# A change to a kernel

A Trainium2 kernel in raw Bass. Each change is traced through the code before it is run; then its result is given, and at the end why.

## The inputs

From the reference program:

~~~python
D_MODEL = 2048
BATCH = 1
SEQ = 256
DEPTH = 1
DEC_BATCH = 1
DEC_SEQ = 32
PAST_LEN = 256
CHUNK = 64
Q_BLOCK = 128
ROPE_THETA = 500000.0
EPS = 1e-6
A_HEADS = 8
A_KV_HEADS = 2
A_HEAD_DIM = 128
A_ROT = A_HEAD_DIM // 4
A_WIDTH = A_HEADS * A_HEAD_DIM
IDX_HEADS = 16
IDX_DIM = 64
IDX_ROT = IDX_DIM // 4
TOPK_MAX = 256
B_HEADS = 8
Q_LORA = 512
KV_LORA = 512
NOPE_DIM = 128
ROPE_DIM = 64
V_DIM = 128
B_WIDTH = B_HEADS * V_DIM
SPLIT_SIZES = (A_WIDTH, A_KV_HEADS * A_HEAD_DIM, A_KV_HEADS * A_HEAD_DIM, A_WIDTH,
               IDX_HEADS * IDX_DIM, IDX_DIM, IDX_HEADS,
               Q_LORA, KV_LORA, ROPE_DIM, B_WIDTH, 2 * D_MODEL)
PROJ_WIDTH = sum(SPLIT_SIZES)
kernel_name = 'dsa_mla_gated_hybrid_stream_step'
_drawn_inputs = setup_inputs
def setup_inputs(seed: int = 0) -> dict:
    key = jax.random.key(seed)
    ks = jax.random.split(key, 20)
    f32 = jnp.float32
    nrm = lambda k, shape, s: jax.random.normal(k, shape, f32) * s
    return {
        'x_prompt': nrm(ks[0], (BATCH, SEQ, D_MODEL), 1.0),
        'x_sample': nrm(ks[1], (DEC_BATCH, DEC_SEQ, D_MODEL), 1.0),
        'cache_a_k': nrm(ks[2], (DEPTH, DEC_BATCH, PAST_LEN, A_KV_HEADS, A_HEAD_DIM), 1.0),
        'cache_a_v': nrm(ks[3], (DEPTH, DEC_BATCH, PAST_LEN, A_KV_HEADS, A_HEAD_DIM), 1.0),
        'cache_idx_k': nrm(ks[4], (DEPTH, DEC_BATCH, PAST_LEN, IDX_DIM), 1.0),
        'cache_mla_ckv': nrm(ks[5], (DEPTH, DEC_BATCH, PAST_LEN, KV_LORA), 1.0),
        'cache_mla_krope': nrm(ks[6], (DEPTH, DEC_BATCH, PAST_LEN, ROPE_DIM), 1.0),
        'norm_g': 1.0 + nrm(ks[7], (DEPTH, D_MODEL), 0.01),
        'w_in': nrm(ks[8], (DEPTH, D_MODEL, PROJ_WIDTH), D_MODEL ** -0.5),
        'w_uq': nrm(ks[9], (DEPTH, Q_LORA, B_HEADS, NOPE_DIM + ROPE_DIM), Q_LORA ** -0.5),
        'q_norm_g': 1.0 + nrm(ks[10], (DEPTH, Q_LORA), 0.01),
        'kv_norm_g': 1.0 + nrm(ks[11], (DEPTH, KV_LORA), 0.01),
        'w_uk': nrm(ks[12], (DEPTH, KV_LORA, B_HEADS, NOPE_DIM), KV_LORA ** -0.5),
        'w_uv': nrm(ks[13], (DEPTH, KV_LORA, B_HEADS, V_DIM), KV_LORA ** -0.5),
        'w_o_a': nrm(ks[14], (DEPTH, A_WIDTH, D_MODEL), A_WIDTH ** -0.5),
        'w_o_b': nrm(ks[15], (DEPTH, B_WIDTH, D_MODEL), B_WIDTH ** -0.5),
        'w_out': nrm(ks[16], (DEPTH, D_MODEL, D_MODEL), D_MODEL ** -0.5),
        'final_g': 1.0 + nrm(ks[17], (D_MODEL,), 0.01),
    }
def setup_inputs(seed=0):
    import zlib
    import numpy as np
    out = dict(_drawn_inputs(seed))
    spreads = {}
    factors = {'cache_mla_krope': 3.687,
     'norm_g': 5.558,
     'q_norm_g': 8.0,
     'kv_norm_g': 5.511,
     'final_g': 5.651}
    for name, (base, spread) in spreads.items():
        noise = np.random.default_rng([zlib.crc32(name.encode()), seed]).standard_normal(out[name].shape)
        drawn = base * np.exp(spread * noise) if base else spread * noise
        out[name] = __import__('jax').numpy.asarray(drawn.astype(out[name].dtype))
    for name, factor in factors.items():
        out[name] = (out[name] * factor).astype(out[name].dtype)
    return out
~~~

## The kernel

This version passes the check below. Parts that the changes do not touch are left out, as marked.

~~~python
from contextlib import ExitStack
import numpy as np
import concourse.bass as bass
from concourse import mybir
F32 = mybir.dt.float32
F32R = mybir.dt.float32r
ALU = mybir.AluOpType
ACT = mybir.ActivationFunctionType
AX_X = mybir.AxisListType.X
P = 128
D_MODEL = 2048
SEQ, DEC, PAST = 256, 32, 256
NTOK = DEC + SEQ
NKEY = PAST + NTOK
# ... lines 15 to 17 left out
A_HEADS, A_KV, A_DIM = 8, 2, 128
GRP = A_HEADS // A_KV
IDX_HEADS, IDX_DIM = 16, 64
B_HEADS, NOPE, ROPE = 8, 128, 64
LORA = 512
KD = D_MODEL // P
KL = LORA // P
KH = KD // 2
# ... lines 26 to 28 left out
TAKEN = -3e38
A_SCALE = A_DIM ** -0.5
B_SCALE = (NOPE + ROPE) ** -0.5
COL_AQ, COL_AK, COL_AV, COL_AGATE, COL_IQ, COL_IK, COL_IW, COL_CQ, COL_CKV, COL_KR, COL_BGATE, COL_MG, PROJ = (
    0, 1024, 1280, 1536, 2560, 3584, 3648, 3664, 4176, 4688, 4752, 5776, 9872)
# ... lines 34 to 53 stand in the diff
    def add(self, ins):
        ins.then_inc(self.sem, 1)
# ... lines 56 to 60 left out
        self.it, self.per, self.start = it, per, self.n
    def leave(self, turns):
        assert self.n - self.start == self.per, (self.n - self.start, self.per)
        self.n, self.it = self.start + self.per * turns, None
def attention_units():
# ... lines 66 to 68 left out
        units += [("A", kind, h) for h in range(GRP * g, GRP * g + GRP) for kind in (1, 2)]
    for g in range(2):
# ... lines 71 to 76 stand in the diff
KEY_TILES = [[(0, P, 0), (P, P, 1), (2 * P, DEC, 2)], [(0, P, 3)], [(0, P, 3), (P, P, 4)]]
V_TILES = [0, P, NEW, PROMPT, PROMPT + P]
# ... lines 79 to 83 left out
def hybrid_layer(nc, d):
# ... lines 85 to 94 left out
    with ctx:
        def sem(name):
            return ctx.enter_context(nc.semaphore(name))
        def at(name, shape, offset, dtype=F32):
            t = nc.alloc_sbuf_tensor_at(name, shape, dtype, offset=offset)
            end = offset + 4 * int(np.prod(shape[1:]))
            assert end <= nc.sbuf_usable_end, (name, end)
            return t, end
        def row(start, *parts):
            made = []
            for name, shape, *dtype in parts:
                t, start = at(name, shape, start, *dtype)
# ... lines 107 to 160 stand in the diff
        raw_landed = [sem(f"raw_landed{i}") for i in range(RAW)]
        hi_done, lo_done, step_done = sem("hi_done"), sem("lo_done"), sem("step_done")
        pair_read, stage_used = sem("pair_read"), sem("stage_used")
        x_landed = [sem(f"x_landed{i}") for i in range(3)]
        consts_landed, past_landed, va_landed = sem("consts_landed"), sem("past_landed"), sem("va_landed")
        ckv_past_landed, res_landed, fg_landed = sem("ckv_past_landed"), sem("res_landed"), sem("fg_landed")
        ss_done, var_done, root_done, xn_done = (sem(n) for n in ("ss_done", "var_done", "root_done", "xn_done"))
        xt_ready, xhi_done, xlo_done = sem("xt_ready"), sem("xhi_done"), sem("xlo_done")
        small_copied, roped, tr_ready, tr_copied = (sem(n) for n in ("small_copied", "roped", "tr_ready", "tr_copied"))
        iw_scaled = sem("iw_scaled")
        idx_ready, relu_done, idx_added = sem("idx_ready"), sem("relu_done"), sem("idx_added")
        lora_copied, sq_done, sumsq_ready, lat_var_done, lat_root_done, lat_normed = (
            sem(n) for n in ("lora_copied", "sq_done", "sumsq_ready", "lat_var_done", "lat_root_done", "lat_normed"))
# ... lines 174 to 179 stand in the diff
        pt_ready, pt_copied, o_ready, o_copied = (sem(n) for n in ("pt_ready", "pt_copied", "o_ready", "o_copied"))
        bias_done = sem("bias_done")
        uq_ready, uq_copied, q_roped = sem("uq_ready"), sem("uq_copied"), sem("q_roped")
        uk_ready, uk_copied, uv_ready, uv_copied = (sem(n) for n in ("uk_ready", "uk_copied", "uv_ready", "uv_copied"))
        gate_copied, gate_used, mg_exp, mg_done = (sem(n) for n in ("gate_copied", "gate_used", "mg_exp", "mg_done"))
        y_ready, y_read, m_done = sem("y_ready"), sem("y_read"), sem("m_done")
        hT_copied, ht_ready, h_added, h_squared, h_ready = (
# ... lines 187 to 189 left out
        kv_out, ckv_out, y_out = sem("kv_out"), sem("ckv_out"), sem("y_out")
        block = ctx.enter_context(nc.Block())
        def landed(step, it=0):
            return 16 * (step // RAW + 1) + (16 if step % RAW < 2 else 0) + 16 * it
        @block.sync
        def _(sp):
# ... lines 196 to 203 left out
            def load_w_in(group, turns, col):
                with sp.Fori(0, turns) as it:
                    for j in range(4):
                        load(steps_of(group) + j, w_in[:, KH * (j % 2):KH * (j % 2) + KH,
                                                       bass.ds(it * 512 + (col + 256 * (j // 2)), 256)], it)
            for half in range(2):
                dst = raw[:, half, :].rearrange("p (k n) -> p k n", k=KH)
                for m, col in enumerate((COL_IK, COL_KR)):
                    sp.dma_start(dst[:, :, m * P:(m + 1) * P],
                                 w_in[:, KH * half:KH * half + KH, col:col + P]).then_inc(raw_landed[half], 16)
            for j in range(8):
                col = COL_IQ + 256 * (j // 2)
# ... lines 216 to 228 stand in the diff
                for j in range(4):
                    w = (w_oa, w_ob)[j % 2]
                    load(STEP_Y + j, w[:, :, bass.ds(it * 512 + 256 * (j // 2), 256)], it)
            with sp.Fori(0, 4) as it:
# ... lines 233 to 240 stand in the diff
        @block.gpsimd
        def _(pool):
            pool.memset(ones[:], 1.0).then_inc(ones_set, 1)
            pool.dma_start(ident[:], d["ident"]).then_inc(consts_landed, 16)
            pool.dma_start(norm_g[:], d["norm_g"]).then_inc(consts_landed, 16)
# ... lines 246 to 278 left out
        def _(pe):
            def three(out, hi, lo, x_h, x_l, first, last):
                nc.tensor.matmul(out, hi, x_h, start=first, stop=False)
                nc.tensor.matmul(out, hi, x_l, start=False, stop=False)
                return nc.tensor.matmul(out, lo, x_h, start=False, stop=last)
# ... lines 284 to 298 stand in the diff
                for half in range(2):
                    half_group(steps_of(group) + half, group, half, x_hi, x_lo, it)
            def w_in_groups(group, turns):
                with pe.Fori(0, turns) as it:
                    for j in range(2):
                        w_in_group(group + j, it)
# ... lines 305 to 344 left out
            for u, (tt, heads) in enumerate(IDX_UNITS):
# ... lines 346 to 348 left out
                for i, h in enumerate(heads):
                    last = nc.tensor.matmul(ps[0:n, 4 + u % 4, i * nk:(i + 1) * nk], iq_t[:, h // 2, t0:t0 + n],
                                            ik_t[:, h % 2, k0:k0 + nk], start=True, stop=True)
                last.then_inc(idx_ready, 1)
# ... lines 353 to 358 stand in the diff
                    last = nc.tensor.matmul(ps[:, 4 + b, 0:NTOK], ones[:], sq_z[:, b, k, :],
                                            start=k == 0, stop=k == KL - 1)
                last.then_inc(sumsq_ready, 1)
            pe.wait_ge(ckv_past_landed, 16)
            for b in range(2):
                for k in range(2):
                    for t in range(2):
# ... lines 366 to 373 stand in the diff
                last.then_inc(tok_ready, 1)
            def scores(u):
# ... lines 376 to 388 left out
                last.then_inc(scores_ready, 1)
            def turn_probs(u):
# ... lines 391 to 396 stand in the diff
            def values(u):
                branch, kind, h = UNITS[u]
                pe.wait_ge(pt_copied, u + 1)
                if u >= 1:
                    pe.wait_ge(o_copied, u)
# ... lines 402 to 407 stand in the diff
                            v = vb[0:nk, t, hh * P:(hh + 1) * P]
                        else:
                            g = h if kind == 0 else h // GRP
                            v = va_past[:, t, g * P:(g + 1) * P] if t < 2 else \
                                kv_tok[0:nk, t - 2, (2 + g) * P:(3 + g) * P]
                        last = nc.tensor.matmul(ps[:, 7, width * i:width * (i + 1)], v,
# ... lines 414 to 422 stand in the diff
                    if u > first:
# ... lines 424 to 433 stand in the diff
                hi, lo = weights(step, KL)
                for i in range(3):
# ... lines 436 to 438 left out
                    for k in range(KL):
                        cols = slice(i * P, (i + 1) * P)
# ... lines 441 to 463 left out
            for n in range(10):
# ... lines 465 to 471 left out
                hi, lo = weights(step, KL)
# ... lines 473 to 478 left out
                last.then_inc(uv_ready, 1)
                if w == 4:
                    pe.wait_ge(uv_ready, n + 1)
                    pe.sem_inc(step_done, 1)
# ... lines 483 to 490 stand in the diff
                if isinstance(it, int) and group == 0:
                    pe.wait_ge(pair_read, G_END)
                else:
                    pe.wait_ge(y_read, 2 * group + b - 1 + 4 * it)
                hi, lo = weights(step, KH)
                for m in range(2):
                    for k in range(KH):
                        cols = slice(m * P, (m + 1) * P)
# ... lines 499 to 506 stand in the diff
                    branch_out(STEP_Y + j, j // 2, j % 2, it)
            def out_group(j, it=0):
                for half in range(2):
                    step = STEP_OUT + 2 * j + half
# ... lines 511 to 534 left out
        def _(act):
            def split_hi(step, it=0):
                act.wait_ge(raw_landed[step % RAW], landed(step, it))
                if step >= 2:
                    act.wait_ge(step_done, step - 1 + RAW * it)
                n = 1536 if STEP_UQ <= step < STEP_UK else 2048
                nc.scalar.copy(w_hi[:, step % 2, 0:n], raw[:, step % RAW, 0:n]).then_inc(hi_done, 1)
            def group_ready(group, it=0):
                act.wait_ge(step_done, steps_of(group) + 2 + RAW * it)
# ... lines 544 to 599 left out
            for u, (tt, heads) in enumerate(IDX_UNITS):
                act.wait_ge(idx_ready, u + 1)
                if u >= 4:
                    act.wait_ge(idx_added, u - 3)
                n, width = TOK[tt][1], KEYS[tt][1] * len(heads)
# ... lines 605 to 611 stand in the diff
                nc.scalar.copy(lat_tiles[:, 2 * (g - G_CQ):2 * (g - G_CQ) + 2, :], pair(g)).then_inc(pair_read, 1)
                if g % 2 == 0:
                    b = (g - G_CQ) // 2
                    act.wait_ge(pair_read, g + 1)
                    nc.scalar.activation(sq_z[:, b, :, :], lora_z[:, b, :, :], ACT.Square).then_inc(sq_done, 1)
            for b in range(2):
                act.wait_ge(past_lat_ready, b + 1)
                if b == 0:
                    act.wait_ge(idx_added, len(IDX_UNITS))
                nc.scalar.copy(ckv_hi[:, 2 * b:2 * b + 2, 0:PAST],
# ... lines 622 to 631 stand in the diff
            def exponentials(u):
                branch, kind, _ = UNITS[u]
                nk = KEYS[kind][1]
# ... lines 635 to 640 stand in the diff
                                     accum_out=sum_p[:, u % 2:u % 2 + 1]).then_inc(p_ready, 1)
            def copy_turned(u):
                act.wait_ge(pt_ready, u + 1)
# ... lines 644 to 649 stand in the diff
                if full < len(tiles):
# ... lines 651 to 663 stand in the diff
                split_hi(STEP_UQ + 2 + j)
                for i in range(3):
# ... lines 666 to 674 left out
            for h in range(B_HEADS):
                act.wait_ge(uk_ready, h + 1)
                nc.scalar.copy(kb_t[:, h, :].rearrange("p (a t) -> p a t", a=2),
                               ps[:, 2 * (h % 2):2 * (h % 2) + 2, 0:NKEY // 2]).then_inc(uk_copied, 1)
# ... lines 679 to 686 stand in the diff
            def merge_exp(group, it=0):
                group_ready(group, it)
                gate_stage_free(group, it)
                nc.scalar.activation(gate_e[:, group % 2, :, :], pair(group), ACT.Exp,
                                     scale=-1.0).then_inc(pair_read, 1)
            for half in range(2):
# ... lines 693 to 699 stand in the diff
                    merge_exp(G_MG + j - 1, it)
# ... lines 701 to 703 left out
            def gate_exp(group, it=0):
# ... lines 705 to 707 left out
                nc.scalar.activation(gate_e[:, group % 2, :, :], pair(group), ACT.Exp,
                                     scale=-1.0).then_inc(pair_read, 1)
# ... lines 710 to 725 left out
            def to_h_stage(j):
# ... lines 727 to 729 left out
                nc.scalar.copy(h_stage[:, j % 2, :, :], pair(j)).then_inc(hT_copied, 1)
            def squares(j):
                act.wait_ge(h_added, j + 1)
# ... lines 733 to 739 stand in the diff
            act.wait_ge(m_done, 8)
# ... lines 741 to 748 left out
            squares(6)
# ... lines 750 to 755 stand in the diff
            def settled(ins):
                dve.wait_ge(dve_self, own.add(ins))
            def split_lo(step, it=0):
                dve.wait_ge(hi_done, step + 1 + RAW * it)
                n = 1536 if STEP_UQ <= step < STEP_UK else 2048
                nc.vector.tensor_tensor(w_lo[:, step % 2, 0:n], raw[:, step % RAW, 0:n],
                                        w_hi[:, step % 2, 0:n].bitcast(F32), ALU.subtract).then_inc(lo_done, 1)
            def refine(r, v, t):
                settled(nc.vector.tensor_tensor(t, r, r, ALU.mult))
                settled(nc.vector.tensor_tensor(t, t, v, ALU.mult))
                settled(nc.vector.tensor_scalar(t, t, -0.5, 1.5, ALU.mult, ALU.add))
                settled(nc.vector.tensor_tensor(r, r, t, ALU.mult))
            nc.vector.memset(ss[:], 1.0).then_inc(ss_cleared, 1)
            dve.wait_ge(ss_done, 3)
# ... lines 770 to 776 stand in the diff
            split_lo(0)
# ... lines 778 to 836 left out
            for u, (tt, heads) in enumerate(IDX_UNITS):
                dve.wait_ge(relu_done, u + 1)
                n, nk = TOK[tt][1], KEYS[tt][1]
                for i, h in enumerate(heads):
# ... lines 841 to 845 left out
                    else:
                        ins = nc.vector.scalar_tensor_tensor(out=s, in0=r, scalar=w, in1=s, op0=ALU.mult, op1=ALU.add)
# ... lines 848 to 858 left out
            def selection(tt):
                n, nk = TOK[tt][1], KEYS[tt][1]
                w = work[0:n, tt, 0:nk]
                settled(nc.vector.tensor_tensor(w, w, score[0:n, tt, 0:nk], ALU.not_equal))
                settled(nc.vector.tensor_scalar(w, w, -1.0, -NEG, ALU.add, ALU.mult))
            rounds = [(1, r) for r in range(TOPK_PROMPT // 8)] + [(2, r) for r in range(TOPK_PROMPT // 8)] \
                + [(0, r) for r in range(TOPK_SAMPLE // 8)]
            n_steps = STEP_UQ - STEP_CQ
            for i in range(n_steps):
                split_lo(STEP_CQ + 2 + i)
                for tt, r in rounds[i * len(rounds) // n_steps:(i + 1) * len(rounds) // n_steps]:
                    take_eight(tt, r)
# ... lines 871 to 878 left out
            for b in range(2):
                dve.wait_ge(past_lat_hi, b + 1)
                cols = slice(2 * b, 2 * b + 2)
                nc.vector.tensor_tensor(ckv_lo[:, cols, 0:PAST], ps[:, 6 + b, :].rearrange("p (k t) -> p k t", k=2),
                                        ckv_hi[:, cols, 0:PAST].bitcast(F32), ALU.subtract).then_inc(past_lat_lo, 1)
# ... lines 884 to 889 stand in the diff
                                                   scalar=lora_g[:, b, k:k + 1], in1=lat_r[:, b, :], op0=ALU.mult,
                                                   op1=ALU.mult).then_inc(lat_normed, 1)
            dve.wait_ge(lat_normed, 2 * KL)
            dve.wait_ge(lat_hi, 1)
            nc.vector.tensor_tensor(cq_lo[:], lora_z[:, 0, :, :], cq_hi[:].bitcast(F32), ALU.subtract).then_inc(lat_lo, 1)
# ... lines 895 to 900 stand in the diff
                dve.wait_ge(scores_ready, u + 1)
                if branch == "A":
                    nc.vector.tensor_tensor_reduce(out=masked[:, i, 0:nk], in0=ps[:, bank, 0:nk], in1=work[:, kind, 0:nk],
                                                   scale=1.0, scalar=TAKEN, op0=ALU.add, op1=ALU.max,
# ... lines 905 to 910 left out
                nc.vector.tensor_scalar(neg_mx[:, i:i + 1], mx[:, i:i + 1], -(A_SCALE if branch == "A" else B_SCALE),
# ... lines 912 to 917 stand in the diff
                                        ALU.mult).then_inc(pn_ready, 1)
            def copy_out(u):
                branch, kind, h = UNITS[u]
                t0, n = TOK[kind]
# ... lines 922 to 925 left out
                                                ps[:, 7, 0:P].rearrange("p (h t) -> p h t", h=4))
# ... lines 927 to 942 stand in the diff
            shape = [P, 4, NTOK]
            settled(nc.vector.tensor_tensor(qr_z[:], qr_z[:], table(4, shape), ALU.mult))
            settled(nc.vector.tensor_tensor(qr_swap[:], qr_swap[:], table(5, shape), ALU.mult))
            nc.vector.tensor_tensor(qr_t[:], qr_z[:], qr_swap[:], ALU.add).then_inc(q_roped, 1)
# ... lines 947 to 949 left out
            dve.wait_ge(ckv_out, 48)
            for n in range(10):
                dve.wait_ge(uv_ready, n + 1)
# ... lines 953 to 977 stand in the diff
            def gated(group, it=0):
                dve.wait_ge(pair_read, group + 1 + 2 * it)
# ... lines 980 to 1030 left out
            split_lo(STEP_OUT)
            merge_b(7)
# ... lines 1033 to 1063 stand in the diff
    for kind, (width, rot) in enumerate(((A_DIM, A_DIM // 4), (IDX_DIM, IDX_DIM // 4), (ROPE, ROPE))):
        half = rot // 2
# ... lines 1066 to 1105 left out
~~~

## The check

Each version is built for the chip and then run in the instruction-level simulator with its race detector on. The run must end, and the outputs must be finite and agree with the reference within bounds. A version can fail by a data race, a semaphore race, a deadlock, NaN or inf, wrong values, a read of memory that it has not written, or a refusal by the build. The simulator fills memory that was never written with NaN and refuses most reads of bytes that still belong to an earlier tile. The race detector takes semaphore waits and drains, with what follows from them, as order. Queue order serves between TensorE's matmuls and transposes, except in the row-tile case below; on another engine it does not order a compute instruction's write after an earlier compute instruction's read, whatever the distance. It also counts as data races, when nothing orders them, two engines on one PSUM bank and 32-partition quadrant, reads included; two matmuls from different row tiles of one tiling mode into one bank and quadrant; and two Pool instructions in which different Q7 cores both read or both write the same 16 partitions, the cores being counted from each operand's start partition. A wait on an engine's compute instruction covers its earlier compute instructions. Most reads of SBUF or PSUM bytes last written under another tensor's name are refused, padding included.

## Change 1, to the kernel above

~~~diff
--- before.py
+++ after.py
@@ -34,20 +34,25 @@
 TOK = [(0, DEC), (DEC, P), (DEC + P, P)]
 NEW = PAST
 PROMPT = PAST + DEC
+DVE_LAST, ACT_LAST = (1, 0), 2
 RAW = 4
-G_SMALL, G_IQ, G_AQ, G_AK, G_AV, G_CQ, G_MG, G_GATE, G_END = 0, 1, 5, 9, 10, 11, 15, 31, 39
+G_SMALL, G_IQ, G_AQ, G_AK, G_AV, G_CQ, G_FILL_A, G_FILL_B, G_MG, G_GATE, G_END = 0, 1, 5, 9, 10, 11, 15, 19, 23, 31, 39
 STEP_CQ = 2 * G_CQ
-STEP_UQ = 2 * G_MG
+STEP_FILL_A = 2 * G_FILL_A
+STEP_UQ = 2 * G_FILL_B
 STEP_UK = STEP_UQ + 4
 STEP_UV = STEP_UK + 2
-STEP_MG = STEP_UV + 2
-STEP_GATE = STEP_MG + 32
+STEP_FILL_B = STEP_UV + 2
+LATE = STEP_FILL_B - STEP_UQ
+STEP_MG = STEP_FILL_B + 8
+STEP_GATE = STEP_MG + 16
 STEP_Y = STEP_GATE + 16
 STEP_OUT = STEP_Y + 16
-STEP_END = STEP_OUT + 16
-LATE = STEP_MG - STEP_UQ
 def steps_of(group):
-    return 2 * group + (LATE if group >= G_MG else 0)
+    return 2 * group + (LATE if group >= G_FILL_B else 0)
+def merge_tile(group):
+    return {G_FILL_A: 8, G_FILL_B: 0, G_MG: 16}[max(g for g in (G_FILL_A, G_FILL_B, G_MG) if g <= group)] \
+        + 2 * (group - max(g for g in (G_FILL_A, G_FILL_B, G_MG) if g <= group))
 class Tally:
     def __init__(self, sem):
         self.sem, self.n, self.it, self.per = sem, 0, None, 0
@@ -71,6 +76,10 @@
         units.append(("B", 0, g))
         units += [("B", kind, h) for h in range(4 * g, 4 * g + 4) for kind in (1, 2)]
     return units
+PIECES = 16
+def pieces(turn, turns, filled):
+    left = PIECES - filled
+    return range(filled + turn * left // turns, filled + (turn + 1) * left // turns) if turn >= 0 else ()
 UNITS = attention_units()
 N_A = sum(u[0] == "A" for u in UNITS)
 KEYS = [(0, PAST + DEC), (PROMPT, P), (PROMPT, 2 * P)]
@@ -107,54 +116,60 @@
                 start = -(-start // 32) * 32
                 made.append(t)
             return (*made, start)
-        (x_hi, x_lo, raw, w_hi, w_lo, ident, ones, rope_tab, norm_g, lora_g, ss, var, root, rstd, newton,
+        (x_hi, x_lo, raw, w_hi, w_lo, ident, ones, rope_tab, norm_g, lora_g, ss, var, root, rstd,
          mx, neg_mx, sum_p, inv_p, o_base) = row(
             -(-nc.sbuf_base // 64) * 64,
             ("x_hi", [P, KD, NTOK], F32R), ("x_lo", [P, KD, NTOK], F32R), ("raw", [P, RAW, 2048]),
             ("w_hi", [P, 2, 2048], F32R), ("w_lo", [P, 2, 2048], F32R), ("ident_sb", [P, P]), ("ones", [P, P]),
             ("rope_sb", [P, 6, NTOK]), ("norm_g_sb", [P, KD]), ("lora_g", [P, 2, KL]), ("ss", [P, 4]),
-            ("var", [P, 4]), ("root", [P, 4]), ("rstd", [P, 4]), ("newton", [P, 4]), ("mx", [P, 2]),
+            ("var", [P, 4]), ("root", [P, 4]), ("rstd", [P, 4]), ("mx", [P, 2]),
             ("neg_mx", [P, 2]), ("sum_p", [P, 2]), ("inv_p", [P, 2]))
         o_t, arena = at("o_t", [P, 16, NTOK], o_base)
         sq_z, lat_var, lat_r, lat_t, _ = row(
             o_base, ("sq_z", [P, 2, KL, NTOK]), ("lat_var", [P, 2, NTOK]), ("lat_r", [P, 2, NTOK]),
             ("lat_t", [P, 2, NTOK]))
-        final_g, h_stage, h_sq, h_ss, _ = row(
-            o_base, ("final_g_sb", [P, D_MODEL]), ("h_stage", [P, 2, 2, NTOK]), ("h_sq", [P, 256]),
-            ("h_ss", [P, 3, 8]))
-        kr_t, probs, masked, probs_t, r1 = row(
-            arena, ("kr_t", [P, 2, NKEY]), ("probs", [P, 2, PAST + DEC]), ("masked", [P, 2, PAST + DEC]),
-            ("probs_t", [P, 2, 3, P]))
-        ckv_past, score, s_end = row(arena + 8 * NKEY, ("ckv_past", [P, 2, LORA]), ("score", [P, 3, PAST + DEC]))
-        assert s_end <= r1
-        (aq_t, ka_t, va_past, kv_tok, work, iw_tok, top8, ik_tok, kr_tok, r4) = row(
-            r1, ("aq_t", [P, 8, NTOK]), ("ka_t", [P, A_KV, NKEY]), ("va_past", [P, 2, 256]),
-            ("kv_tok", [P, 3, 512]), ("work", [P, 3, PAST + DEC]),
+        og_lo, _ = at("og_lo", [P, 16, NTOK], o_base, F32R)
+        at_x = arena + 8 * NKEY
+        at_f = at_x + 18432
+        at_y = at_f + 32 * NTOK
+        at_v = at_y + 32 * NTOK + 32 * NKEY + 16 * NTOK
+        kr_t, _ = at("kr_t", [P, 2, NKEY], arena)
+        x_tok, _ = at("x_tok", [P, 3, D_MODEL], at_y)
+        x_sq, _ = at("x_sq", [P, 2, D_MODEL], at_x)
+        probs_a, masked, probs_ta, aq_t, ka_t, va_past, kv_tok, work, at_l = row(
+            at_y, ("probs_a", [P, 2, PAST + DEC]), ("masked", [P, 2, PAST + DEC]), ("probs_ta", [P, 2, 3, P]),
+            ("aq_t", [P, 8, NTOK]), ("ka_t", [P, A_KV, NKEY]), ("va_past", [P, 2, 256]), ("kv_tok", [P, 3, 512]),
+            ("work", [P, 3, PAST + DEC]))
+        cq_hi, cq_lo, ckv_tok, iw_tok, top8, ik_tok, kr_tok, _ = row(
+            at_l, ("cq_hi", [P, KL, NTOK], F32R), ("cq_lo", [P, KL, NTOK], F32R), ("ckv_tok", [P, 3, LORA]),
             ("iw_tok", [P, 3, IDX_HEADS]), ("top8", [P, 2, 8]), ("ik_tok", [P, 3, P]), ("kr_tok", [P, 3, ROPE]))
-        iq_t, r5 = at("iq_t", [P, 8, NTOK], r4)
-        lora_z, _ = at("lora_z", [P, 2, KL, NTOK], r4)
-        (z_stage, z_shuf, z_cos, ik_t, ik_z, kr_swap, relu_ring, k_past, idx_past, kr_past, _) = row(
-            r5, ("z_stage", [P, 2, 2, NTOK]), ("z_shuf", [P, 2, NTOK]), ("z_cos", [P, 2, NTOK]),
-            ("ik_t", [P, 2, NKEY]), ("ik_z", [P, NTOK]), ("kr_swap", [P, NTOK]), ("relu_ring", [P, 4, 512]),
-            ("k_past", [P, 2, 256]), ("idx_past", [P, 2, 2 * IDX_DIM]), ("kr_past", [P, 2, 2 * ROPE]))
-        cq_hi, cq_lo, ckv_tok, r6 = row(
-            r5, ("cq_hi", [P, KL, NTOK], F32R), ("cq_lo", [P, KL, NTOK], F32R), ("ckv_tok", [P, 3, LORA]))
-        qr_z, vb, v_end = row(r4, ("qr_z", [P, 4, NTOK]), ("vb", [P, 5, 1024]))
+        ckv_past, score, s_end = row(at_y, ("ckv_past", [P, 2, LORA]), ("score", [P, 3, PAST + DEC]))
+        relu_ring, _ = at("relu_ring", [P, 4, 512], at_l)
+        k_past, idx_past, kr_past, _ = row(
+            at_l + 32 * NTOK, ("k_past", [P, 2, 256]), ("idx_past", [P, 2, 2 * IDX_DIM]), ("kr_past", [P, 2, 2 * ROPE]))
+        iq_t, _ = at("iq_t", [P, 8, NTOK], at_f)
+        lora_z, _ = at("lora_z", [P, 2, KL, NTOK], at_f)
+        z_stage, z_shuf, z_cos, ik_t, ik_z, kr_swap, _ = row(
+            at_x, ("z_stage", [P, 2, 2, NTOK]), ("z_shuf", [P, 2, NTOK]), ("z_cos", [P, 2, NTOK]),
+            ("ik_t", [P, 2, NKEY]), ("ik_z", [P, NTOK]), ("kr_swap", [P, NTOK]))
+        ckv_hi, ckv_lo, _ = row(at_x, ("ckv_hi", [P, KL, NKEY], F32R), ("ckv_lo", [P, KL, NKEY], F32R))
+        probs_b, probs_tb, p_end = row(at_x, ("probs_b", [P, 2, PAST + DEC]), ("probs_tb", [P, 2, 3, P]))
+        assert p_end <= at_f - 32 * NTOK
+        qn_t, kb_t, qr_z, v_start = row(
+            at_y, ("qn_t", [P, 8, NTOK]), ("kb_t", [P, B_HEADS, NKEY]), ("qr_z", [P, 4, NTOK]))
+        assert v_start == at_v
         qr_t = qr_z
-        qr_swap, _ = at("qr_swap", [P, 4, NTOK], r4 + 16 * NTOK)
-        ckv_hi, ckv_lo, _ = row(
-            max(r6, v_end), ("ckv_hi", [P, KL, NKEY], F32R), ("ckv_lo", [P, KL, NKEY], F32R))
-        qn_t, kb_t, b1 = row(r1, ("qn_t", [P, 8, NTOK]), ("kb_t", [P, B_HEADS, NKEY]))
-        assert b1 <= r4
-        merge_g, og_hi, og_lo, gate_e, gate_x, _ = row(
-            arena, ("merge_g", [P, 32, NTOK]), ("og_hi", [P, 16, NTOK], F32R), ("og_lo", [P, 16, NTOK], F32R),
-            ("gate_e", [P, 2, 2, NTOK]), ("gate_x", [P, 2, 2, NTOK]))
-        y_a, _ = at("y_a", [P, 2, NTOK], o_base)
-        y_b, _ = at("y_b", [P, 2, NTOK], o_base + 8 * NTOK)
+        vb, _ = at("vb", [P, 5, 1024], at_v)
+        qr_swap, _ = at("qr_swap", [P, 4, NTOK], at_l + 32 * NTOK)
+        merge_g, _ = at("merge_g", [P, 32, NTOK], at_f - 32 * NTOK)
+        og_hi, gate_e, gate_x, y_a, y_b, _ = row(
+            at_y + 64 * NTOK, ("og_hi", [P, 16, NTOK], F32R), ("gate_e", [P, 2, 2, NTOK]),
+            ("gate_x", [P, 2, 2, NTOK]), ("y_a", [P, 2, NTOK]), ("y_b", [P, 2, NTOK]))
         m_hi, m_lo = x_hi, x_lo
-        x_tok, _ = at("x_tok", [P, 3, D_MODEL], r1)
-        x_sq, _ = at("x_sq", [P, 2, D_MODEL], r4)
-        h_tok, _ = at("h_tok", [P, 3, D_MODEL], arena)
+        h_tok, _ = at("h_tok", [P, 3, D_MODEL], at_f - 32 * NTOK)
+        final_g, h_stage, h_sum, h_sq, h_ss, _ = row(
+            at_y + 64 * NTOK, ("final_g_sb", [P, D_MODEL]), ("h_stage", [P, 2, 2, NTOK]),
+            ("h_sum", [P, 2, 3, 256]), ("h_sq", [P, 256]), ("h_ss", [P, 3, 8]))
         ps = ctx.enter_context(nc.psum_tensor("ps", [P, 8, 512], F32))
         def pair(n):
             return ps[:, 2 * (n % 2):2 * (n % 2) + 2, 0:NTOK]
@@ -174,6 +189,7 @@
         lat_hi, lat_lo, past_lat_ready, past_lat_hi, past_lat_lo, tok_ready, tok_copied = (
             sem(n) for n in ("lat_hi", "lat_lo", "past_lat_ready", "past_lat_hi", "past_lat_lo", "tok_ready",
                              "tok_copied"))
+        h_weighted, h_rstd, h_ready_act = sem("h_weighted"), sem("h_rstd"), sem("h_ready_act")
         ones_set, ss_cleared, h_cleared = sem("ones_set"), sem("ss_cleared"), sem("h_cleared")
         scores_ready, scores_read, neg_ready, p_ready, pn_ready = (
             sem(n) for n in ("scores_ready", "scores_read", "neg_ready", "p_ready", "pn_ready"))
@@ -216,13 +232,15 @@
                 load(steps_of(G_IQ) + j, w_in[:, KH * (j % 2):KH * (j % 2) + KH, col:col + 256])
             load_w_in(G_AQ, 3, COL_AQ)
             load_w_in(G_CQ, 2, COL_CQ)
+            load_w_in(G_FILL_A, 2, COL_MG + P * merge_tile(G_FILL_A))
             for j in range(4):
                 load(STEP_UQ + j, w_uq[:, :, 384 * j:384 * j + 384], part=slice(0, 4 * 384))
             for j in range(2):
                 load(STEP_UK + j, w_uk[:, :, 512 * j:512 * j + 512])
             for j in range(2):
                 load(STEP_UV + j, w_uv[:, :, 512 * j:512 * j + 512])
-            load_w_in(G_MG, 8, COL_MG)
+            load_w_in(G_FILL_B, 2, COL_MG + P * merge_tile(G_FILL_B))
+            load_w_in(G_MG, 4, COL_MG + P * merge_tile(G_MG))
             load_w_in(G_GATE, 2, COL_AGATE)
             load_w_in(G_GATE + 4, 2, COL_BGATE)
             with sp.Fori(0, 4) as it:
@@ -233,8 +251,12 @@
                 for j in range(4):
                     load(STEP_OUT + j, w_out[:, KH * (j % 2):KH * (j % 2) + KH,
                                              bass.ds(it * 512 + 256 * (j // 2), 256)], it)
-            for tt, (t0, n) in enumerate(TOK):
-                sp.wait_ge(h_ready, tt + 1)
+            for i, tt in enumerate((*DVE_LAST, ACT_LAST)):
+                (t0, n) = TOK[tt]
+                if tt == ACT_LAST:
+                    sp.wait_ge(h_ready_act, 1)
+                else:
+                    sp.wait_ge(h_ready, i + 1)
                 dst = d["y_sample"] if tt == 0 else d["y_prompt"][t0 - DEC:t0 - DEC + n, :]
                 sp.dma_start(dst, h_tok[0:n, tt, :]).then_inc(y_out, 16)
             sp.wait_ge(y_out, 48)
@@ -284,15 +306,26 @@
             def weights(step, k):
                 cols = 1536 if STEP_UQ <= step < STEP_UK else 2048
                 return [w[:, step % 2, 0:cols].rearrange("p (k n) -> p k n", k=k) for w in (w_hi, w_lo)]
+            def half_tile(step, group, half, m, x_h, x_l):
+                hi, lo = weights(step, KH)
+                cols = slice(m * P, (m + 1) * P)
+                for k in range(KH):
+                    last = three(pair(group)[:, m, :], hi[:, k, cols], lo[:, k, cols], x_h[:, KH * half + k, :],
+                                 x_l[:, KH * half + k, :], half == 0 and k == 0, half == 1 and k == KH - 1)
+                return last
             def half_group(step, group, half, x_h, x_l, it=0):
                 pe.wait_ge(lo_done, step + 1 + RAW * it)
-                hi, lo = weights(step, KH)
-                for m in range(2):
-                    for k in range(KH):
-                        cols = slice(m * P, (m + 1) * P)
-                        last = three(pair(group)[:, m, :], hi[:, k, cols], lo[:, k, cols], x_h[:, KH * half + k, :],
-                                     x_l[:, KH * half + k, :], half == 0 and k == 0, half == 1 and k == KH - 1)
-                last.then_inc(step_done, 1)
+                half_tile(step, group, half, 0, x_h, x_l)
+                half_tile(step, group, half, 1, x_h, x_l).then_inc(step_done, 1)
+            def fill(first_group, i):
+                group, half, m = first_group + i // 4, i // 2 % 2, i % 2
+                if i % 4 == 0:
+                    pe.wait_ge(pair_read, group - 1)
+                if m == 0:
+                    pe.wait_ge(lo_done, steps_of(group) + half + 1)
+                last = half_tile(steps_of(group) + half, group, half, m, x_hi, x_lo)
+                if m == 1:
+                    last.then_inc(step_done, 1)
             def w_in_group(group, it=0):
                 if group >= 2:
                     pe.wait_ge(pair_read, group - 1 + 2 * it)
@@ -353,6 +386,7 @@
             w_in_groups(G_CQ, 2)
             pe.wait_ge(ones_set, 1)
             pe.wait_ge(relu_done, len(IDX_UNITS))
+            fill(G_FILL_A, 0)
             for b in range(2):
                 pe.wait_ge(sq_done, b + 1)
                 for k in range(KL):
@@ -366,8 +400,10 @@
                         last = nc.tensor.transpose(ps[:, 6 + b, (2 * k + t) * P:(2 * k + t + 1) * P],
                                                    ckv_past[:, t, (2 * b + k) * P:(2 * b + k + 1) * P], ident[:])
                 last.then_inc(past_lat_ready, 1)
+            for i in range(1, 4):
+                fill(G_FILL_A, i)
             pe.wait_ge(lat_normed, 2 * KL)
-            pe.wait_ge(past_lat_lo, 1)
+            pe.wait_ge(past_lat_lo, 2)
             for tt, (t0, n) in enumerate(TOK):
                 for k in range(KL):
                     last = nc.tensor.transpose(ps[0:n, 4 + tt, k * P:(k + 1) * P], lora_z[:, 1, k, t0:t0 + n], ident[:])
@@ -391,6 +427,7 @@
                 pe.wait_ge(pn_ready, u + 1)
                 if u >= 1:
                     pe.wait_ge(pt_copied, u)
+                probs = (probs_a, probs_b)[u >= N_A]
                 for j, (off, nk, _) in enumerate(KEY_TILES[UNITS[u][1]]):
                     last = nc.tensor.transpose(ps[0:nk, 6, j * P:(j + 1) * P], probs[:, u % 2, off:off + nk], ident[:])
                 last.then_inc(pt_ready, 1)
@@ -402,6 +439,7 @@
                 tiles = KEY_TILES[kind]
                 heads = range(4 * h, 4 * h + 4) if branch == "B" and kind == 0 else [h]
                 width = P // len(heads)
+                probs_t = (probs_ta, probs_tb)[u >= N_A]
                 for i, hh in enumerate(heads):
                     for j, (_, nk, t) in enumerate(tiles):
                         if branch == "B":
@@ -414,9 +452,11 @@
                                                 probs_t[0:nk, u % 2, j, width * i:width * (i + 1)],
                                                 start=j == 0, stop=j == len(tiles) - 1)
                 last.then_inc(o_ready, 1)
-            def attention(first, end):
+            def attention(first, end, group, filled):
                 scores(first)
                 for u in range(first, end):
+                    for i in pieces(u - first, end - first, filled):
+                        fill(group, i)
                     if u + 1 < end:
                         scores(u + 1)
                     turn_probs(u)
@@ -424,10 +464,10 @@
                         values(u - 1)
                 values(end - 1)
             pe.wait_ge(tok_copied, 3)
-            pe.wait_ge(past_lat_lo, 2)
             pe.wait_ge(va_landed, 16)
-            attention(0, N_A)
-            pe.wait_ge(pair_read, G_MG)
+            attention(0, N_A, G_FILL_A, 4)
+            pe.wait_ge(lat_lo, 2)
+            pe.wait_ge(pair_read, G_FILL_B)
             for j in range(4):
                 step = STEP_UQ + j
                 pe.wait_ge(lo_done, step + 1)
@@ -483,8 +523,8 @@
             pe.wait_ge(q_roped, 1)
             pe.wait_ge(uk_copied, B_HEADS)
             pe.wait_ge(uv_copied, 10)
-            attention(N_A, len(UNITS))
-            w_in_groups(G_MG, 8)
+            attention(N_A, len(UNITS), G_FILL_B, 0)
+            w_in_groups(G_MG, 4)
             w_in_groups(G_GATE, 4)
             def branch_out(step, group, b, it=0):
                 pe.wait_ge(lo_done, step + 1 + RAW * it)
@@ -499,8 +539,9 @@
                         last = three(ps[:, 2 * b + m, 0:NTOK], hi[:, k, cols], lo[:, k, cols], og_hi[:, 8 * b + k, :],
                                      og_lo[:, 8 * b + k, :], k == 0, k == KH - 1)
                 last.then_inc(step_done, 1)
-            pe.wait_ge(gate_used, G_END - G_MG)
             for j in range(4):
+                if j < 2:
+                    pe.wait_ge(gate_used, G_END - G_MG - 4 * (1 - j))
                 branch_out(STEP_Y + j, j // 2, j % 2)
             with pe.Fori(0, 3) as it:
                 for j in range(4, 8):
@@ -605,7 +646,7 @@
                 nc.scalar.activation(relu_ring[0:n, u % 4, 0:width], ps[0:n, 4 + u % 4, 0:width], ACT.Relu,
                                      scale=IDX_DIM ** -0.5).then_inc(relu_done, 1)
             lat_tiles = lora_z[:].rearrange("p b k t -> p (b k) t")
-            for g in range(G_CQ, G_MG):
+            for g in range(G_CQ, G_FILL_A):
                 for half in range(2):
                     split_hi(2 * g + 2 + half)
                 group_ready(g)
@@ -622,10 +663,12 @@
                                ps[:, 6 + b, :].rearrange("p (k t) -> p k t", k=2)).then_inc(past_lat_hi, 1)
             act.wait_ge(lat_var_done, 1)
             nc.scalar.activation(lat_t[:], lat_var[:], ACT.Sqrt).then_inc(lat_root_done, 1)
+            split_hi(STEP_FILL_A + 2)
             act.wait_ge(lat_normed, KL)
             nc.scalar.copy(cq_hi[:], lora_z[:, 0, :, :]).then_inc(lat_hi, 1)
             act.wait_ge(lat_normed, 2 * KL)
             nc.scalar.copy(ckv_hi[:, :, NEW:NKEY], lora_z[:, 1, :, :]).then_inc(lat_hi, 1)
+            split_hi(STEP_FILL_A + 3)
             for tt, (_, n) in enumerate(TOK):
                 act.wait_ge(tok_ready, tt + 1)
                 nc.scalar.copy(ckv_tok[0:n, tt, :], ps[0:n, 4 + tt, :]).then_inc(tok_copied, 1)
@@ -635,6 +678,7 @@
                 act.wait_ge(neg_ready, u + 1)
                 if u >= 2:
                     act.wait_ge(pt_ready, u - 1)
+                probs = (probs_a, probs_b)[u >= N_A]
                 src = masked[:, u % 2, 0:nk] if branch == "A" else ps[:, 4 + u % 2, 0:nk]
                 nc.scalar.activation(probs[:, u % 2, 0:nk], src, ACT.Exp, bias=neg_mx[:, u % 2:u % 2 + 1],
                                      scale=A_SCALE if branch == "A" else B_SCALE,
@@ -644,6 +688,7 @@
                 if u >= 2:
                     act.wait_ge(o_ready, u - 1)
                 tiles = KEY_TILES[UNITS[u][1]]
+                probs_t = (probs_ta, probs_tb)[u >= N_A]
                 full = sum(nk == P for _, nk, _ in tiles)
                 last = nc.scalar.copy(probs_t[:, u % 2, 0:full, :],
                                       ps[:, 6, 0:full * P].rearrange("p (j q) -> p j q", j=full))
@@ -651,13 +696,28 @@
                     nk = tiles[full][1]
                     last = nc.scalar.copy(probs_t[0:nk, u % 2, full, :], ps[0:nk, 6, full * P:(full + 1) * P])
                 last.then_inc(pt_copied, 1)
-            def attention(first, end):
+            def fill_exp(group):
+                group_ready(group)
+                t = merge_tile(group)
+                nc.scalar.activation(merge_g[:, t:t + 2, :], pair(group), ACT.Exp, scale=-1.0).then_inc(pair_read, 1)
+            def after(group, i):
+                if i % 2 == 1:
+                    split_hi(steps_of(group) + i // 2 + 2)
+                if i % 4 == 3:
+                    fill_exp(group + i // 4)
+            def attention(first, end, group, filled):
                 exponentials(first)
                 for u in range(first, end):
+                    for i in pieces(u - first - 1, end - first, filled):
+                        after(group, i)
+                    copy_turned(u)
                     if u + 1 < end:
                         exponentials(u + 1)
-                    copy_turned(u)
-            attention(0, N_A)
+                for i in pieces(end - first - 1, end - first, filled):
+                    after(group, i)
+            act.wait_ge(lat_lo, 2)
+            fill_exp(G_FILL_A)
+            attention(0, N_A, G_FILL_A, 4)
             act.wait_ge(kv_out, 12 * 16)
             act.wait_ge(o_ready, N_A)
             for j in range(4):
@@ -679,8 +739,9 @@
                 if h % 4 == 3:
                     split_hi(STEP_UV + h // 4)
             for half in range(2):
-                split_hi(STEP_MG + half)
-            attention(N_A, len(UNITS))
+                split_hi(STEP_FILL_B + half)
+            act.wait_ge(uv_ready, 10)
+            attention(N_A, len(UNITS), G_FILL_B, 0)
             def gate_stage_free(group, it):
                 if not (isinstance(it, int) and group < G_MG + 2):
                     act.wait_ge(gate_used, group - G_MG - 1 + 2 * it)
@@ -693,7 +754,7 @@
                 split_hi(STEP_MG + 2 + half)
             act.wait_ge(o_copied, len(UNITS))
             merge_exp(G_MG)
-            with act.Fori(0, 7) as it:
+            with act.Fori(0, 3) as it:
                 for j in range(2, 4):
                     for half in range(2):
                         split_hi(STEP_MG + 2 * j + half, it)
@@ -733,7 +794,7 @@
                 for tt, (_, n) in enumerate(TOK):
                     if j + tt:
                         act.wait_ge(h_squared, 3 * j + tt)
-                    nc.scalar.activation(h_sq[0:n, :], h_tok[0:n, tt, 256 * j:256 * j + 256], ACT.Square,
+                    nc.scalar.activation(h_sq[0:n, :], h_sum[0:n, j % 2, tt, :], ACT.Square,
                                          accum_out=h_ss[0:n, tt, j:j + 1]).then_inc(h_squared, 1)
             for half in range(2):
                 split_hi(STEP_OUT + half)
@@ -750,6 +811,11 @@
             squares(7)
             act.wait_ge(h_var_done, 1)
             nc.scalar.activation(root[:, 0:3], var[:, 0:3], ACT.Sqrt).then_inc(h_root_done, 1)
+            act.wait_ge(h_rstd, 1)
+            act.wait_ge(h_weighted, 1)
+            n = TOK[ACT_LAST][1]
+            nc.scalar.activation(h_tok[0:n, ACT_LAST, :], h_tok[0:n, ACT_LAST, :], ACT.Copy,
+                                 scale=rstd[0:n, ACT_LAST:ACT_LAST + 1]).then_inc(h_ready_act, 1)
         @block.vector
         def _(dve):
             own = Tally(dve_self)
@@ -770,7 +836,7 @@
             nc.vector.tensor_scalar(var[:, 0:3], ss[:, 0:3], 1.0 / D_MODEL, EPS, ALU.mult, ALU.add).then_inc(var_done, 1)
             dve.wait_ge(root_done, 1)
             settled(nc.vector.reciprocal(rstd[:, 0:3], root[:, 0:3]))
-            refine(rstd[:, 0:3], var[:, 0:3], newton[:, 0:3])
+            refine(rstd[:, 0:3], var[:, 0:3], root[:, 0:3])
             for tt, (_, n) in enumerate(TOK):
                 nc.vector.tensor_scalar(x_tok[0:n, tt, :], x_tok[0:n, tt, :], rstd[0:n, tt:tt + 1], None,
                                         ALU.mult).then_inc(xn_done, 1)
@@ -884,6 +950,7 @@
             dve.wait_ge(lat_root_done, 1)
             settled(nc.vector.reciprocal(lat_r[:], lat_t[:]))
             refine(lat_r[:], lat_var[:], lat_t[:])
+            split_lo(STEP_FILL_A + 2)
             for b in range(2):
                 for k in range(KL):
                     nc.vector.scalar_tensor_tensor(out=lora_z[:, b, k, :], in0=lora_z[:, b, k, :],
@@ -895,6 +962,7 @@
             dve.wait_ge(lat_hi, 2)
             nc.vector.tensor_tensor(ckv_lo[:, :, NEW:NKEY], lora_z[:, 1, :, :], ckv_hi[:, :, NEW:NKEY].bitcast(F32),
                                     ALU.subtract).then_inc(lat_lo, 1)
+            split_lo(STEP_FILL_A + 3)
             def row_max(u):
                 branch, kind, _ = UNITS[u]
                 nk, bank, i = KEYS[kind][1], 4 + u % 2, u % 2
@@ -912,6 +980,7 @@
                                         None, ALU.mult).then_inc(neg_ready, 1)
             def normalise(u):
                 nk, i = KEYS[UNITS[u][1]][1], u % 2
+                probs = (probs_a, probs_b)[u >= N_A]
                 dve.wait_ge(p_ready, u + 1)
                 settled(nc.vector.reciprocal(inv_p[:, i:i + 1], sum_p[:, i:i + 1]))
                 nc.vector.tensor_scalar(probs[:, i, 0:nk], probs[:, i, 0:nk], inv_p[:, i:i + 1], None,
@@ -927,16 +996,35 @@
                 else:
                     ins = nc.vector.tensor_copy(o_t[:, base + h, t0:t0 + n], ps[:, 7, 0:P])
                 ins.then_inc(o_copied, 1)
-            def attention(first, end):
+            def fill_sigmoid(group):
+                dve.wait_ge(pair_read, group + 1)
+                t = merge_tile(group)
+                g = merge_g[:, t:t + 2, :]
+                settled(nc.vector.tensor_scalar(g, g, 1.0, None, ALU.add))
+                settled(nc.vector.reciprocal(g, g))
+            def attention(first, end, group, filled):
                 row_max(first)
                 for u in range(first, end):
+                    normalise(u)
+                    before = [i for i in pieces(u - first - 1, end - first, filled)]
+                    for i in before:
+                        if i % 2 == 1:
+                            split_lo(steps_of(group) + i // 2 + 2)
                     if u + 1 < end:
                         row_max(u + 1)
-                    normalise(u)
                     if u > first:
                         copy_out(u - 1)
+                    for i in before:
+                        if i % 4 == 3:
+                            fill_sigmoid(group + i // 4)
                 copy_out(end - 1)
-            attention(0, N_A)
+                for i in pieces(end - first - 1, end - first, filled):
+                    if i % 2 == 1:
+                        split_lo(steps_of(group) + i // 2 + 2)
+                    if i % 4 == 3:
+                        fill_sigmoid(group + i // 4)
+            fill_sigmoid(G_FILL_A)
+            attention(0, N_A, G_FILL_A, 4)
             for j in range(2, 5):
                 split_lo(STEP_UQ + j)
             dve.wait_ge(uq_copied, 12)
@@ -953,25 +1041,25 @@
                 nc.vector.tensor_copy(vb[:, n % 5, 512 * (n // 5):512 * (n // 5) + 512], ps[:, n % 4, :])\
                     .then_inc(uv_copied, 1)
             for half in range(2):
-                split_lo(STEP_MG + half)
-            attention(N_A, len(UNITS))
+                split_lo(STEP_FILL_B + half)
+            attention(N_A, len(UNITS), G_FILL_B, 0)
             def merge_sigmoid(group, it=0):
                 dve.wait_ge(pair_read, group + 1 + 2 * it)
                 e = gate_e[:, group % 2, :, :]
                 settled(nc.vector.tensor_scalar(e, e, 1.0, None, ALU.add))
                 settled(nc.vector.reciprocal(e, e))
-                nc.vector.tensor_copy(merge_g[:, bass.ds(it * 4 + 2 * (group - G_MG), 2), :], e)\
+                nc.vector.tensor_copy(merge_g[:, bass.ds(it * 4 + merge_tile(group), 2), :], e)\
                     .then_inc(gate_used, 1)
             for half in range(2):
                 split_lo(STEP_MG + 2 + half)
             merge_sigmoid(G_MG)
-            with dve.Fori(0, 7) as it:
+            with dve.Fori(0, 3) as it:
                 own.enter(it, 4)
                 for j in range(2, 4):
                     for half in range(2):
                         split_lo(STEP_MG + 2 * j + half, it)
                     merge_sigmoid(G_MG + j - 1, it)
-            own.leave(7)
+            own.leave(3)
             for half in range(2):
                 split_lo(STEP_GATE + half)
             merge_sigmoid(G_GATE - 1)
@@ -1033,31 +1121,42 @@
             split_lo(STEP_OUT + 1)
             def add_residual(j):
                 dve.wait_ge(ht_ready, j + 1)
+                if j >= 2:
+                    dve.wait_ge(h_squared, 3 * (j - 1))
+                cols = slice(256 * j, 256 * j + 256)
                 for tt, (_, n) in enumerate(TOK):
-                    h = h_tok[0:n, tt, 256 * j:256 * j + 256]
-                    last = nc.vector.tensor_tensor(h, h, ps[0:n, 4 + tt, 0:256], ALU.add)
+                    last = nc.vector.tensor_tensor(h_sum[0:n, j % 2, tt, :], h_tok[0:n, tt, cols],
+                                                   ps[0:n, 4 + tt, 0:256], ALU.add)
                 last.then_inc(h_added, 1)
+                dve.wait_ge(h_added, j + 1)
+                for tt, (_, n) in enumerate(TOK):
+                    last = nc.vector.tensor_tensor(h_tok[0:n, tt, cols], h_sum[0:n, j % 2, tt, :],
+                                                   final_g[0:n, cols], ALU.mult)
+                return last
             for half in range(2):
                 split_lo(STEP_OUT + 2 + half)
             nc.vector.memset(h_ss[:], 1.0).then_inc(h_cleared, 1)
             dve.wait_ge(res_landed, 48)
+            dve.wait_ge(fg_landed, 16)
             for j in range(2, 8):
                 for half in range(2):
                     split_lo(STEP_OUT + 2 * j + half)
                 add_residual(j - 2)
             add_residual(6)
-            add_residual(7)
+            add_residual(7).then_inc(h_weighted, 1)
             dve.wait_ge(h_squared, 24)
             settled(nc.vector.tensor_reduce(ss[:, 0:3], h_ss[:], AX_X, ALU.add))
             nc.vector.tensor_scalar(var[:, 0:3], ss[:, 0:3], 1.0 / D_MODEL, EPS, ALU.mult, ALU.add)\
                 .then_inc(h_var_done, 1)
             dve.wait_ge(h_root_done, 1)
             settled(nc.vector.reciprocal(rstd[:, 0:3], root[:, 0:3]))
-            refine(rstd[:, 0:3], var[:, 0:3], newton[:, 0:3])
-            dve.wait_ge(fg_landed, 16)
-            for tt, (_, n) in enumerate(TOK):
-                nc.vector.scalar_tensor_tensor(out=h_tok[0:n, tt, :], in0=h_tok[0:n, tt, :], scalar=rstd[0:n, tt:tt + 1],
-                                               in1=final_g[0:n, :], op0=ALU.mult, op1=ALU.mult).then_inc(h_ready, 1)
+            refine(rstd[:, 0:3], var[:, 0:3], root[:, 0:3])
+            nc.vector.sem_inc(h_rstd, 1)
+            dve.wait_ge(h_weighted, 1)
+            for i, tt in enumerate(DVE_LAST):
+                n = TOK[tt][1]
+                nc.vector.tensor_scalar(h_tok[0:n, tt, :], h_tok[0:n, tt, :], rstd[0:n, tt:tt + 1], None, ALU.mult)\
+                    .then_inc(h_ready, 1)
 def rope_tables():
     pos = np.concatenate([PAST + np.arange(DEC), np.arange(SEQ)]).astype(np.float32)
     tables = np.zeros((6, P, NTOK), np.float32)
~~~

### Trace

1. The diff, hunk by hunk.
- Constants: fill groups G_FILL_A=15 and G_FILL_B=19, G_MG=23; STEP_FILL_A=30, STEP_UQ=38, UK=42, UV=44, FILL_B=46, MG=54, GATE=70, Y=86, OUT=102. `merge_tile` and `pieces` are added.
- Layout: `newton` removed; `probs` and `probs_t` split in two; og_lo placed over o_t; `h_sum` added; almost every arena tensor moved.
- Semaphores h_weighted, h_rstd and h_ready_act are added.
- SP: loads reordered; the output loop uses two ready semaphores.
- PE: `half_tile`, `fill`, pieces in `attention`, the past_lat_lo wait moved and raised, lat_lo and gate_used waits changed.
- ACT: loop bound G_FILL_A, splits of 32 and 33, fills, reordered attention, the final scale of tile 2.
- DVE: splits of 32 and 33, sigmoid fills, reordered attention, 3 merge turns, a rewritten residual tail.

2. Step numbers. `steps_of(19)` = 38+8 = 46, `steps_of(23)` = 54, `steps_of(31)` = 70, all equal to the constants. STEP_UQ moves from 30 to 38, both 2 mod 4, so the `landed` formula keeps its phase. The numbering is consistent.

3. Are all printed users of STEP_UQ still right? In the DVE block, outside every hunk, stands:
`n_steps = STEP_UQ - STEP_CQ`
`for i in range(n_steps): split_lo(STEP_CQ + 2 + i)`
Before: 30-22 = 8, hence steps 24 to 31. After: 38-22 = 16, hence steps 24 to 39. The hunks on either side begin at old lines 770 and 884, and this loop lies between them, so it is unchanged in text and doubled in trips.

4. The loop against ACT, by hand. ACT runs `for g in range(G_CQ, G_FILL_A)` with `split_hi(2 * g + 2 + half)`: g=11 gives 24, 25; g=12 gives 26, 27; g=13 gives 28, 29; g=14 gives 30, 31. hi_done therefore reaches 32.
- DVE i=0: split_lo(24) waits hi_done >= 25, met.
- DVE i=7: split_lo(31) waits hi_done >= 32, met.
- DVE i=8: split_lo(32) waits hi_done >= 33.
The next ACT split is `split_hi(STEP_FILL_A + 2)`, step 32, and it follows `act.wait_ge(lat_var_done, 1)` and the Sqrt in ACT program order.

5. Who raises lat_var_done, and could it come before DVE's trip 8? Its line is left out. The data settle its place: lat_var needs the sums of squares from PE, PE waits `sq_done`, and the second sq_done (b=1) is raised by ACT after pair(14) is copied. That copy needs group 14, steps 28 and 29, whose lo halves DVE produces at trips i=4 and i=5 of this very loop. A producer ahead of the loop could not have run in the passing version. Inside the loop only `take_eight` follows each split. Its unseen body worked on the top-k data in the passing version, and 8 trips carried all rounds. The producer is thus after the loop.

6. The cycle: DVE is held at hi_done >= 33; ACT's 33rd split is held behind lat_var_done >= 1; DVE would raise lat_var_done only after leaving the loop. No other printed instruction increments hi_done, and every `split_hi` of step 32 or more comes after that ACT wait. PE cannot help: it issues the past transposes and fill pieces 1 to 3, then stands at `pe.wait_ge(lat_normed, 2 * KL)`, which DVE owes too. This holds on every schedule.

7. Had it gone through, lo_done would be counted twice, because `split_lo(STEP_FILL_A + 2)` and `+ 3` appear again afterwards. That is behind the stop.

8. Remaining places: the layout. 8*NKEY = 4352; at_f = at_x+18432; at_y = at_f+9216. merge_g spans at_f-9216 to at_y+18432. Fill A uses tiles 8 to 15, exactly at_f to at_y, over lora_z. ACT's fill_exp follows `act.wait_ge(lat_lo, 2)` and three tok_ready waits, so lora_z's DVE and PE readers are finished. Fill B's tiles 0 to 7 overlie ckv_hi/lo; `act.wait_ge(uv_ready, 10)` covers PE's reads. probs_b and probs_tb end at at_x+5376, below at_x+9216.

9. Does qr_swap have a free home? It lies at at_l+9216, the start of ckv_tok, whose output DMA is counted by ckv_out. DVE writes it with `ALU.mult` before its printed `dve.wait_ge(ckv_out, 48)`, and ACT's printed wait is `kv_out` only. kv_out would not stand in for ckv_out here, since it counts other, earlier DMAs. The first writer's lines are left out; this is a likely race, but later than the stop.

10. ckv_past now starts at at_y, over x_tok, which it did not touch before. Its load is in the omitted Pool lines, so whether it waits for x_tok's readers cannot be read. If it does not, a race would arise early; this stays open.

11. Attention order. N_A = 18, filled 4: turns 1, 2, 4 and 5 give pieces 4, 5, 6 and 7. ACT's `after(15, 5)` comes in unit 3 and splits step 34, waiting for step 32, which PE finishes in unit 2. The last, i=15, splits step 39. PE issues scores(u+1) before turn_probs(u), and DVE normalises u before row_max(u+1). No cycle arises here. Branch B splits 48 to 55, meeting STEP_MG+2 afterwards.

12. Tail. gate_used is 8+4 = 12 before og's A half is read and 16 before the B half. `own.enter(it, 4)` matches two sigmoids of two settled instructions. h_sum slot j%2 is rewritten behind `h_squared` >= 3(j-1), which covers squares of j-2. h_tok is rewritten after h_added. ACT's Copy waits h_rstd and h_weighted. These close.

13. Weighing: steps 3 to 6 give a cycle between DVE and ACT, certain from printed constants and loops. The qr_swap race lies behind it, and the ckv_past question rests on unseen lines. The forecast is a run that never ends, with DVE waiting for hi_done 33 and ACT for lat_var_done 1.

Verdict before the run: it deadlocks (chance of passing: 3 in 100).

### Result

The version deadlocked.

~~~text
DeadlockException: Deadlock detected!
simulate(): machine quiescent with 11 timeline(s) still parked — deadlock:
  Core 0: DVE waits for ACT, ACT waits for DVE.
  The program has branches, so an instruction said to be still to come may never run.
  Core 0: DVE is stuck at I-5692 (TensorTensor, kernel.py:827): hi_done (Sem104) is 32 and must be >= 33. ACT I-4607 (TensorCopy, kernel.py:582) would add 1, but comes 2 instructions after I-4604, where ACT is stuck; 61 more instructions would add to it.
  Core 0: ACT is stuck at I-4604 (Activation, kernel.py:665): lat_var_done (Sem136) is 0 and must be >= 1. DVE I-5780 (TensorScalarPtr, kernel.py:943) would add 1, but comes 52 instructions after I-5692, where DVE is stuck.
  Core 0: PE is stuck at I-1411 (EventSemaphore, just before kernel.py:409): lat_normed (Sem138) is 0 and must be >= 8. DVE I-5798 (TensorScalarPtr, kernel.py:956) would add 1, but comes 62 instructions after I-5692, where DVE is stuck; 7 more instructions would add to it.
  Core 0: PL is stuck at I-576 (D
~~~

## Trying a fix

Steps 3 to 6 found it: DVE `hi_done` 32 of 33 is split_lo(32), ACT `lat_var_done` 0 of 1 the other end. `n_steps` must end at `STEP_FILL_A`. The likely race of step 9, likewise a dependency the move left uncovered, needs ACT to await `ckv_out`.

~~~diff
--- before.py
+++ after.py
@@ -720,4 +720,5 @@
             attention(0, N_A, G_FILL_A, 4)
             act.wait_ge(kv_out, 12 * 16)
+            act.wait_ge(ckv_out, 48)
             act.wait_ge(o_ready, N_A)
             for j in range(4):
@@ -930,5 +931,5 @@
             rounds = [(1, r) for r in range(TOPK_PROMPT // 8)] + [(2, r) for r in range(TOPK_PROMPT // 8)] \
                 + [(0, r) for r in range(TOPK_SAMPLE // 8)]
-            n_steps = STEP_UQ - STEP_CQ
+            n_steps = STEP_FILL_A - STEP_CQ
             for i in range(n_steps):
                 split_lo(STEP_CQ + 2 + i)
~~~

The loop again has 8 trips, steps 24 to 31, and the later splits of 32 and 33 keep `lo_done` in step with `hi_done`. The added wait names the same 48 that DVE awaits later, and holds ACT only after branch A. Risks are the unseen loads and fills in bytes that moved: `ckv_past` now lies over `x_tok`, and `ik_t` over `x_sq`. A hidden race there is quite possible. Chance of passing: 62 in 100.

The patched version passed the check.

The run confirms that both hunks together build, end and pass; it was not made on a chip. The bound cures the deadlock and keeps both fills. The `ckv_out` wait rests on a guess at left-out lines and was not run alone, so the race that it is meant to close is unproven. It gives up any overlap of the latent output DMA with ACT's work after branch A. The forecast's doubts over `ckv_past` and `ik_t` brought no report.

## Why change 1 failed

The deciding rule comes from the code and the message: a semaphore wait holds what follows on that engine, so the consumer of `hi_done` may not ask for more splits than its producer makes before needing that consumer. In the kernel before the change, STEP_UQ was 30, the value that STEP_FILL_A has now, and the bound gave ACT's count. A chip would hang too, since the Trainium skill (Debugging Trainium Hangs) names unsatisfiable semaphore waits as a cause of hangs.

The trace in hindsight. Steps 3 to 6 decided it, and the message bears out both waits and the PE stop. Step 8 is false in "Fill B's tiles 0 to 7 overlie ckv_hi/lo": the tiles cover at_x+9216 to at_x+18432, while ckv_hi ends at at_x+8704, so only ckv_lo is overlaid. Step 5 placed lat_var_done by inference from left-out lines; the message confirms it. Step 9's likely race of qr_swap with the ckv_tok output rests on a left-out first writer. The patched version adds a wait on ACT against it, which covers the overwrite only if that writer comes after the wait, and no run had the new bound without that wait. Step 10's doubt over ckv_past is settled for the checker only, as the patched version passes with that layout and changes nothing in it.

To carry over. When a change inserts steps between two named constants, recompute every loop bound formed from their difference, also in lines outside the diff, and compare each engine's trip count with the engine that feeds its semaphore.
